# A change to a kernel

A Trainium2 kernel in Tile. Each change is traced through the code before it is run; then its result is given, and at the end why.

## The inputs

From the reference program:

~~~python
D_MODEL = 1024
BATCH = 1
SEQ = 256
DEPTH = 2
GRID_W = 64
CTX_LEN = 256
EPS = 1e-6
ROPE_BASE = 10000.0
N_MOD = 9
N_MOD_CTX_LAST = 5
N_BRANCH = 4
BRANCH_W = 512
FFN_HIDDEN = 2816
MLA_HEADS = 4
MLA_NOPE = 128
MLA_ROPE = 64
MLA_V = 128
MLA_Q_RANK = 256
MLA_KV_RANK = 256
MLA_BLOCK = 128
HY_W = 512
HY_EMB = 33
HY_FILT = 64
HY_SHORT = 3
HY_FAST_PCT = 0.3
HY_SLOW_PCT = 1.5
HY_TARGET = 1e-2
S5_W = 512
S5_H = 16
S5_G = S5_W // S5_H
S5_P = 64
NA_HEADS = 8
NA_DIM = 64
NA_WIN_R = 8
NA_WIN_C = 16
IN_SPLITS = (MLA_KV_RANK, MLA_ROPE, NA_HEADS * NA_DIM, NA_HEADS * NA_DIM, S5_W,
             MLA_Q_RANK, NA_HEADS * NA_DIM, 3 * HY_W, N_BRANCH * D_MODEL)
N_KV_SIDE = 5
N_IN = sum(IN_SPLITS)
N_CTX_COLS = sum(IN_SPLITS[:N_KV_SIDE])
kernel_name = 'hybrid_mla_hyena_s5_natten_block'
~~~

The reference program's inputs, by name, type and shape:

~~~text
x: float32 [1, 256, 1024]
c: float32 [1, 1024]
ctx: float32 [1, 256, 1024]
c_ctx: float32 [1024]
w_mod: float32 [2, 1024, 9216]
b_mod: float32 [2, 9216]
norm_g: float32 [2, 6, 1024]
ffn_w_in: float32 [2, 2, 1024, 5632]
ffn_w_out: float32 [2, 2, 2816, 1024]
w_in: float32 [2, 1024, 8256]
mla_g_q: float32 [2, 256]
mla_g_kv: float32 [2, 256]
mla_w_uq: float32 [2, 256, 4, 192]
mla_w_ukv: float32 [2, 256, 4, 256]
na_rpb: float32 [2, 8, 15, 31]
hy_conv_w: float32 [2, 3, 1536]
hy_conv_b: float32 [2, 1536]
hy_bias: float32 [2, 512]
hy_w1: float32 [2, 33, 64]
hy_b1: float32 [2, 64]
hy_freq1: float32 [2, 64]
hy_w2: float32 [2, 64, 64]
hy_b2: float32 [2, 64]
hy_freq2: float32 [2, 64]
hy_w3: float32 [2, 64, 1024]
s5_lam_re: float32 [2, 2, 32, 64]
s5_lam_im: float32 [2, 2, 32, 64]
s5_log_dt: float32 [2, 2, 32]
s5_b_re: float32 [2, 2, 32, 64, 16]
s5_b_im: float32 [2, 2, 32, 64, 16]
s5_c_re: float32 [2, 2, 32, 16, 64]
s5_c_im: float32 [2, 2, 32, 16, 64]
s5_d: float32 [2, 512]
s5_w_glu: float32 [2, 512, 1024]
s5_b_glu: float32 [2, 1024]
w_branch: float32 [2, 4, 512, 1024]
w_out: float32 [2, 1024, 1024]
~~~

## The kernel

This version passes the check below. Parts that the changes do not touch are left out, as marked.

~~~python
import math
from contextlib import ExitStack
import numpy as np
import concourse.bass as bass
import concourse.tile as tile
from concourse import mybir
from concourse.masks import make_identity
F32 = mybir.dt.float32
F32R = mybir.dt.float32r
BF16 = mybir.dt.bfloat16
AF = mybir.ActivationFunctionType
ALU = mybir.AluOpType
AX = mybir.AxisListType
P = 128
D = 1024
KT = 8
L = 2
NF = 22
NTOK = 512
EPS = 1e-6
EBASE = float(np.float32(np.e))
RMS_D = 32.0
Z_CKV, Z_KR, Z_NK, Z_U, Z_CQ, Z_NQ, Z_HY, Z_GATE = 0, 2, 3, 7, 11, 13, 17, 29
def _rope_swap():
    i = np.arange(64).reshape(2, 2, 16)
    return i[:, ::-1, :].reshape(64)
def _constants():
    f32 = np.float32
# ... lines 29 to 33 left out
    fwd = np.stack([cf, -sf], 0).reshape(2, 2, P, 256).transpose(2, 0, 1, 3)
    inv = np.stack([cf.T, -sf.T], 0).reshape(2, 2, P, 256).transpose(2, 0, 1, 3) / 256.0
# ... lines 36 to 45 left out
    c["decay"] = np.exp(-t01 * deltas).astype(f32).reshape(2, P, 512).transpose(1, 0, 2)
# ... lines 47 to 51 left out
    cos = np.stack([cs, cs], 2).reshape(256, 64).T
    sin = np.stack([-sn, sn], 2).reshape(256, 64).T
# ... lines 54 to 60 left out
    e = np.zeros((4, 32, 16), f32)
    e[:, :16] = np.eye(16)
    c["eye16"] = e.reshape(P, 16)
    return c
NFIN = 6
RAW0 = 16
WPF = 2
OW = 1.0
JB = 8
def layout(i):
    i = {k: np.asarray(v) for k, v in i.items()}
    o = {}
    o["ctx"] = i["ctx"].reshape(2, P, D)
    o["x"] = i["x"].reshape(2, P, D)
# ... lines 75 to 80 stand in the diff
    o["fin"] = i["ffn_w_in"].reshape(L, 2, KT, P, 2, NF, P).transpose(0, 1, 5, 4, 3, 2, 6)
    def outw(w, nk):
        s = w.shape[:-2]
        ns = len(s)
        r = w.reshape(s + (nk, P, 2, 512))
        na = (nk - NFIN) // 2
        a = r[..., : 2 * na, :, :, :].reshape(s + (na, 2, P, 2, 512))
        pre = tuple(range(ns))
        a = a.transpose(pre + (ns + 3, ns, ns + 2, ns + 1, ns + 4))
        b = w.reshape(s + (nk, P, D))[..., nk - NFIN :, :, :]
        return a, b
    o["foa"], o["fob"] = outw(i["ffn_w_out"], NF)
    o["woa"], o["wob"] = outw(i["w_out"], KT)
# ... lines 94 to 100 left out
    o["winf"] = fm.reshape(L, KT, P, 61, P).transpose(0, 3, 2, 1, 4)
    o["winv"] = part(3).reshape(L, 2, 4, P, 2, 256).transpose(0, 4, 1, 3, 2, 5)
    o["gq"] = i["mla_g_q"].reshape(L, 2, P).transpose(0, 2, 1)
    o["gkv"] = i["mla_g_kv"].reshape(L, 2, P).transpose(0, 2, 1)
    uq = i["mla_w_uq"]
    uq = np.concatenate([uq, uq[..., 128 + _rope_swap()]], -1)
    o["wuq"] = uq.reshape(L, 2, P, 2, 2, 256).transpose(0, 3, 2, 1, 4, 5)
    o["wukv"] = i["mla_w_ukv"].reshape(L, 2, P, 2, 2, 256).transpose(0, 3, 2, 1, 4, 5)
# ... lines 109 to 112 left out
    o["rpb"] = i["na_rpb"][:, :, dr, dc].reshape(L, 4, 2, 2, P, 256).transpose(0, 1, 4, 2, 3, 5)
    o["cw"] = i["hy_conv_w"].reshape(L, 3, 12, P).transpose(0, 3, 2, 1)
    o["cb"] = i["hy_conv_b"].reshape(L, 12, P).transpose(0, 2, 1)
    o["hyd"] = i["hy_bias"].reshape(L, 1, 512)
    o["hw1"], o["hw2"], o["hw3"] = i["hy_w1"], i["hy_w2"], i["hy_w3"]
    o["hv"] = np.stack([i["hy_b1"], i["hy_freq1"], i["hy_b2"], i["hy_freq2"]], -1)
    def sp(a):
        return a.reshape(L, 2, 2, 8, 2, 64).transpose(4, 5, 0, 3, 1, 2).reshape(P, 64)
    dt = np.broadcast_to(i["s5_log_dt"][..., None], (L, 2, 32, 64))
    o["s5p"] = np.stack([sp(i["s5_lam_re"]), sp(i["s5_lam_im"]), sp(dt)], 1)
    def bp(a):
        return a.reshape(L, 2, 2, 8, 2, 64, 16).transpose(0, 3, 4, 5, 1, 2, 6)
    def cp(a):
        return a.reshape(L, 2, 2, 8, 2, 16, 64).transpose(0, 3, 4, 6, 1, 2, 5)
    o["s5bc"] = np.stack(
        [bp(i["s5_b_re"]), bp(i["s5_b_im"]), cp(i["s5_c_re"]), cp(i["s5_c_im"])], 4
    ).reshape(L, 8, P, 4, 64)
    d = i["s5_d"].reshape(L, 2, 8, 2, 16)
    d = np.concatenate([d, d], -1)
    o["s5d"] = d.transpose(1, 3, 4, 0, 2).reshape(P, L, 8)
    o["wglu"] = i["s5_w_glu"].reshape(L, 4, P, 2, 4, P).transpose(0, 4, 2, 1, 3, 5)
    o["bglu"] = i["s5_b_glu"].reshape(L, 8, P).transpose(0, 2, 1)
    o["wbr"] = i["w_branch"].reshape(L, 4, 4, P, 4, 256).transpose(0, 1, 4, 3, 2, 5)
    o.update(_constants())
    return {k: np.ascontiguousarray(v) for k, v in o.items()}
def build(tc, A):
    nc = tc.nc
    V, S, G, T = nc.vector, nc.scalar, nc.gpsimd, nc.tensor
    st = ExitStack()
    PS = bass.MemoryType.PSUM
    def pool(stack, name, bufs=1, space=None, side=None):
        if space is None:
            return stack.enter_context(tc.tile_pool(name=name, bufs=bufs, side=side, reuse_waits="tile"))
        return stack.enter_context(tc.tile_pool(name=name, bufs=bufs, space=space))
    def dma(o, i):
        return nc.sync.dma_start(o, i)
    def after(*ins):
        stack = ExitStack()
        for i in ins:
            stack.enter_context(tc.issue_after(i.ins))
        return stack
    with st, tc.manual_schedule(engines={mybir.EngineType.PE}):
        cp = pool(st, "cp")
        hp = pool(st, "hp")
        wp = pool(st, "wp", 3)
        rp = pool(st, "rp", 4)
        sp = pool(st, "sp", 2)
        psa = pool(st, "psa", 4, PS)
        psy = pool(st, "psy", 4, PS)
        dp = pool(st, "dp", 1, bass.MemoryType.DRAM)
        ident = cp.tile([P, P], F32, name="ident")
        make_identity(nc, ident)
        mhalf = cp.tile([P, 4], F32, name="mhalf")
        V.memset(mhalf, -0.5)
        ones = cp.tile([P, 1], F32, name="ones")
# ... lines 168 to 177 left out
        mark = {}
        def wchunk(src, shape, place=None):
            w = rp.tile(shape, F32, tag="raw", name="raw")
            dma(w, src)
            wh = place() if place else wp.tile(shape, F32R, tag="wh", name="wh")
            wl = place() if place else wp.tile(shape, F32R, tag="wl", name="wl")
            mark["wh"] = S.activation(wh, w, AF.Copy)
            mark["wl"] = V.tensor_tensor(wl, w, wh.bitcast(F32), op=ALU.subtract)
            return wh, wl
# ... lines 187 to 192 left out
        def split(hi, lo, src, scale=1.0):
            S.activation(hi, src, AF.Copy, scale=scale)
# ... lines 195 to 198 left out
        def rstd(ss0, ss1, n, w=1):
# ... lines 200 to 205 left out
            mark["pool"] = G.tensor_tensor(r[:, :w], v[:, :w], mhalf[:, :w], op=ALU.pow)
            return r
        md = [cp.tile([P, 2, 72], F32, name=f"md{l}") for l in range(L)]
        ngt = [cp.tile([P, 6, KT], F32, name=f"ng{l}") for l in range(L)]
        bmt = [cp.tile([P, 72], F32, name=f"bm{l}") for l in range(L)]
        for l in range(L):
            dma(ngt[l], A["ng"][l])
            dma(bmt[l], A["bmod"][l])
        def mod_steps(l, js, act, raw=None):
            if callable(act):
                act = act()
            for j in js:
                ss = [1] if l == 1 and j >= 5 else [0, 1]
                for k in range(KT):
                    w = raw() if raw else rp.tile([P, D], F32, tag="raw", name="raw")
# ... lines 221 to 223 left out
                    for s in ss if both else [1]:
# ... lines 225 to 227 left out
                        V.scalar_tensor_tensor(
                            jk, w, 0.5, act[s], op0=ALU.mult, op1=ALU.mult, accum_out=md[l][:, s, c : c + 1]
                        )
                    if not both and (0 in ss or k % 2):
                        s = ss[0]
                        G.tensor_tensor(w, w, act[s], op=ALU.mult)
                        S.activation(w, w, AF.Copy, scale=0.5, accum_out=md[l][:, s, c : c + 1])
                    n = 4 if raw else KT
                    if (k + 1) % n == 0:
                        for s in ss:
                            m = md[l][:, s, c + 1 - n : c + 1]
                            V.tensor_tensor(m, m, bmt[l][:, c + 1 - n : c + 1], op=ALU.add)
                    yield
        def mod_flow(l, js, act, raw=None):
# ... lines 242 to 244 left out
            ws, back = {}, []
            def load(n):
                if n < len(tiles):
                    j, k = tiles[n]
                    ws[n] = raw() if raw else rp.tile([P, D], F32, tag="raw", name="raw")
                    (G.dma_start if raw else dma)(ws[n], A["wmod"][l, j, k])
            def finish():
                while back:
                    back.pop(0)()
            def sums(w, s, c):
                with after(mark["wh"]):
                    S.activation(w, w, AF.Copy, scale=0.5, accum_out=md[l][:, s, c : c + 1])
            def bias(j, ss):
                for s in ss:
                    m = md[l][:, s, j * KT : (j + 1) * KT]
                    V.tensor_tensor(m, m, bmt[l][:, j * KT : (j + 1) * KT], op=ALU.add)
            if raw:
                load(0)
                yield
            for n, (j, k) in enumerate(tiles):
                finish()
                if not raw:
                    load(n)
                c = j * KT + k
                w = ws.pop(n)
                ss = [1] if l == 1 and j >= 5 else [0, 1]
                both = l == 0 and j >= JB
                fast = ss if both else [1]
                slow = [s for s in ss if s not in fast]
                for s in fast:
                    jk = sp.tile([P, D], BF16, tag="sq", name="jk", bufs=1)
                    with after(mark["wl"]):
                        V.scalar_tensor_tensor(
                            jk, w, 0.5, act[s], op0=ALU.mult, op1=ALU.mult, accum_out=md[l][:, s, c : c + 1]
                        )
                for s in slow:
                    G.tensor_tensor(w, w, act[s], op=ALU.mult)
                    back.append(lambda w=w, s=s, c=c: sums(w, s, c))
                if k == KT - 1:
                    back.append(lambda j=j, ss=ss: bias(j, ss))
                if raw:
# ... lines 286 to 291 stand in the diff
        def pre_coeff(l, base, gi, streams):
            a = cp.tile([P, 2, KT], F32, tag="pa", name="pa", bufs=2)
            for s in streams:
                V.scalar_tensor_tensor(
                    a[:, s], md[l][:, s, (base + 1) * KT : (base + 2) * KT], 1.0, ngt[l][:, gi], op0=ALU.add, op1=ALU.mult
                )
                V.tensor_scalar(a[:, s], a[:, s], RMS_D, None, op0=ALU.mult)
            return lambda s, k: (a[:, s, k : k + 1], md[l][:, s, base * KT + k : base * KT + k + 1])
        def gate_rows(l, base, gi, fac, streams):
            gr = cp.tile([P, 2, D], F32, tag="grow", name="grow", bufs=1)
            gc = cp.tile([P, 2, KT], F32, tag="gc", name="gc", bufs=2)
            for s in streams:
                V.scalar_tensor_tensor(
                    gc[:, s], md[l][:, s, (base + 2) * KT : (base + 3) * KT], fac * RMS_D, ngt[l][:, gi], op0=ALU.mult, op1=ALU.mult
                )
            s0, n = streams[0], len(streams)
            ps = psy.tile([P, 512], F32, tag="py", name="psg")
            T.transpose(ps[: n * KT, :P], gc[:, s0:].rearrange("p s k -> p (s k)"), ident)
            gs = sp.tile([P, 512], F32, tag="t", name="gs")[:, :P]
            S.activation(gs[: n * KT], ps[: n * KT, :P], AF.Copy)
            gd = dp.tile([1, 2 * D], F32, tag="gd", name="gd", bufs=2)
            dma(gd[:, : n * D].rearrange("o (k p) -> (o k) p", p=P), gs[: n * KT])
            dma(gr[:, s0:].rearrange("p s d -> p (s d)"), gd[:, : n * D].to_broadcast([P, n * D]))
            return gr
        def new_h():
            hh = hp.tile([P, KT, NTOK], F32R, tag="hh", name="hh")
            hl = hp.tile([P, KT, NTOK], F32R, tag="hl", name="hl")
# ... lines 319 to 322 left out
        def norm_rows(xr, ss):
            r = rstd(ss[:, 0:1], ss[:, 1:2], D)
            xn = [sp.tile([P, 512], F32, tag="xn", name="xn", bufs=4) for _ in range(2)]
            mark["xn"] = V.tensor_scalar(xn[0], xr[:, :512], r[:, :1], None, op0=ALU.mult)
            S.activation(xn[1], xr[:, 512:], AF.Copy, scale=r[:, :1])
            return xn
        def norm_turn(xn, hfs=(0, 1)):
            pts = {}
            for hf in hfs:
                pts[hf] = (psy if hf else psa).tile([P, 512], F32, tag="py" if hf else "pa", name="pt")
# ... lines 333 to 336 left out
        def norm_cols(pts, t, coeff, h, hfs=(0, 1), swap=0):
            s = t // 2
            hh, hl = h
            c = slice(t * P, (t + 1) * P)
            for hf in hfs:
# ... lines 342 to 349 left out
                ks = slice(hf * 4, hf * 4 + 4)
                if hf == swap:
                    V.tensor_copy(hh[:, ks, c], h3)
                else:
                    mark["act"] = S.activation(hh[:, ks, c], h3, AF.Copy)
                mark["dve"] = V.tensor_tensor(hl[:, ks, c], h3, hh[:, ks, c].bitcast(F32), op=ALU.subtract)
        def boundary(m, ys, xr, nxt):
# ... lines 357 to 359 left out
            for d in range(2):
                mark["ssq"] = sumsq(ss, d, ys[d])
                tt.append(sp.tile([P, 512], F32, tag="t", name="tt"))
# ... lines 363 to 365 left out
            for d in range(2):
                dd = slice(d * 512, (d + 1) * 512)
                mark["stt"] = V.scalar_tensor_tensor(xr[:, dd], tt[d], r[:, :1], xr[:, dd], op0=ALU.mult, op1=ALU.add)
# ... lines 369 to 378 left out
            def turn(hfs=(0, 1)):
                if not box:
                    box.append(norm_turn(xn))
                norm_cols(box[0], m, nxt["coeff"], nxt["h"], hfs)
            return turn
        def outproj(lhs, nk, wa, wb, toks, nxt, xpool2, place, step=lambda w: None):
# ... lines 385 to 394 left out
            for d in range(2):
                for m in toks:
                    pl, tg = (psy, "py") if d == 0 else (psa, "pa")
                    ys[m][d] = pl.tile([P, 512], F32, tag=tg, name="y")
                for c in range(na):
                    wh, wl = wchunk(wa[d, c], [P, 2, 512])
                    for j in range(2):
                        for m in toks:
                            om(m, d, 2 * c + j, wh[:, j], wl[:, j])
# ... lines 404 to 406 left out
            for i, m in enumerate(toks):
                xr = (xpool2() if i < 2 else xp).tile([P, D], F32, tag="xr", name="xr", bufs=2)
                dma(xr, nxt["src"][m])
                for d in range(2):
                    dd = slice(d * 512, (d + 1) * 512)
# ... lines 412 to 415 left out
                late.append(boundary(m, ys[m], xr, nxt))
            if nxt["out"] is not None:
                return []
            if len(toks) == 2:
                with after(mark["ssq"], mark["stt"]):
                    late[0]([0])
                with after(mark["xn"]):
# ... lines 423 to 426 left out
        LAT, CTX = slice(256, 512), slice(0, 256)
# ... lines 428 to 435 left out
        def unit(l, i, h, f, ab, cs_all):
            hh, hl = h
            box, done, joint_ = [], {}, [False]
            def run(cs, upto=KT):
                if not box:
                    box.append(wchunk(A["fin"][l, i, f, ab], [P, KT, P]))
                    box.append(None)
# ... lines 443 to 447 left out
                if box[1] is None:
                    box[1] = psa.tile([P, 512], F32, tag="pa", name="pin")
                (wh, wl), ps = box
                mm3(ps[:, c], [(wh[:, k], wl[:, k], hh[:, k, c], hl[:, k, c]) for k in range(k0, upto)], k0 == 0, upto == KT and not (joint and c is LAT))
# ... lines 452 to 455 left out
        def ffn(l, i, h, late, toks, nxt, gp, step, rows, fill, begun=(), xpool2=None):
            g = []
            begun = list(begun)
            cs_all = slice(min(toks) * P, NTOK)
            def new_unit(f, ab):
                return begun.pop(0) if begun else unit(l, i, h, f, ab, cs_all)
            def gate(f, ps):
# ... lines 463 to 468 left out
                g.append((gg[:, 0], gg[:, 1]))
            for f in range(NF):
                u = [new_unit(f, ab) for ab in range(2)]
                if late and f == 0:
                    u2 = [new_unit(1, ab) for ab in range(2)]
                    pss = []
                    def keep(v):
                        def run(cs):
                            ps = v(cs)
                            if cs is CTX:
                                pss.append(ps)
# ... lines 480 to 494 left out
            def lhs(kt, m):
                ms = slice(m * P, (m + 1) * P)
# ... lines 497 to 507 left out
        def act_load():
            a = [xp.tile([P, D], F32, tag="xr", name="act") for _ in range(2)]
            for s in range(2):
                dma(a[s], actd[s].to_broadcast([P, D]))
# ... lines 512 to 516 left out
        def ahead(stack, gp, name, slices):
# ... lines 518 to 521 left out
            gen = s5_tables(E, L - 1, slices, tabd, sds, tq, lambda: psy.tile([P, 512], F32, tag="py", name="pn"))
# ... lines 523 to 533 left out
        def stepper(gens, total, skip=0):
            todo = [g for g, _ in gens]
            rate = sum(c for _, c in gens) / total
            state = {"credit": 0.0, "skip": skip}
            def step(weight):
                if state["skip"]:
                    state["skip"] -= 1
                    return
                state["credit"] += rate * weight
                while todo and state["credit"] > 1e-6:
                    try:
                        next(todo[0])
                        state["credit"] -= 1.0
                    except StopIteration:
                        todo.pop(0)
            return step
        class Gates:
            def __init__(self, stack, name, before=None):
                self.stack, self.name, self.before, self.pools = stack, name, before or {}, []
            def __call__(self, i):
                while len(self.pools) <= i:
                    n = len(self.pools)
                    if n in self.before:
# ... lines 557 to 567 stand in the diff
                V.scalar_tensor_tensor(acf, acg, 1.0, acf, op0=ALU.add, op1=ALU.mult)
                for s in range(2):
                    for hf in range(2):
                        ps = psa.tile([P, 512], F32, tag="pa", name="psr")
                        for j in range(4):
                            T.matmul(
                                ps[:, j * P : (j + 1) * P],
                                lhsT=acf[:, s, hf * 4 + j : hf * 4 + j + 1].to_broadcast([P, P]),
                                rhs=ident,
                                start=True,
                                stop=True,
                            )
                        S.activation(act[s][:, hf * 512 : (hf + 1) * 512], ps, AF.Copy)
                    dma(actd[s], act[s][0:1])
                xs0, xn0, pt0 = {}, {}, {}
                for t in TALL:
                    xs0[t] = tp.tile([P, D], F32, name=f"x0_{t}")
                raw0 = lambda: tp.tile([P, D], F32, tag="raw0", name="raw0", bufs=RAW0)
                ms0 = mod_steps(0, [0], act, raw0)
                pm = [psy.tile([P, 512], F32, tag="py", name="pm1") for _ in range(2)]
                def rows0(t, load=True):
                    if load:
# ... lines 590 to 594 left out
                row = tp.tile([2, D], F32, name="mrow")
                ca = cp.tile([P, 2, KT], F32, tag="pa", name="pa", bufs=2)
                co = lambda s, k: (ca[:, s, k : k + 1], md[0][:, s, k : k + 1])
                h = new_h()
                begun = [unit(0, 0, h, f, ab, slice(0, NTOK)) for f, ab in ((0, 0), (0, 1), (1, 0))]
                late = []
                def ctx_cols(t):
                    norm_cols(norm_turn(xn0[t], [0]), t, co, h, [0])
                    late.append(lambda: norm_cols(norm_turn(xn0[t], [1]), t, co, h, [1], t % 2))
# ... lines 604 to 614 left out
                for hf in range(2):
                    hs = slice(hf * 512, (hf + 1) * 512)
                    kc = slice(KT + hf * 4, KT + hf * 4 + 4)
                    for q in range(4):
                        next(ms0)
                        w = raw0()
                        mark["sp"] = dma(w, A["wm1"][hf, q])
                        for k in range(2):
                            T.matmul(
                                pm[hf][0:2],
                                lhsT=acf[:, :, 2 * q + k],
# ... lines 626 to 637 left out
                    S.activation(row[:, hs], pm[hf][0:2], AF.Copy, scale=0.5)
                    for f in START[4] if hf else ():
                        f()
                    pmt = psy.tile([P, 512], F32, tag="py", name="pmt")
                    for k in range(4):
                        T.transpose(pmt[:, 2 * k : 2 * k + 2], row[:, hs][:, k * P : (k + 1) * P], ident[:2, :2])
                    pmv = pmt[:, :8].rearrange("p (k s) -> p s k", s=2)
                    for s in (1, 0):
                        V.tensor_tensor(md[0][:, s, kc], pmv[:, s], bmt[0][:, kc], op=ALU.add)
                        V.scalar_tensor_tensor(
                            ca[:, s, hf * 4 : hf * 4 + 4], md[0][:, s, kc], 1.0, ngt[0][:, 0, hf * 4 : hf * 4 + 4], op0=ALU.add, op1=ALU.mult
                        )
                        V.tensor_scalar(ca[:, s, hf * 4 : hf * 4 + 4], ca[:, s, hf * 4 : hf * 4 + 4], RMS_D, None, op0=ALU.mult)
                    for t in TLAT:
                        norm_cols(pt0[t], t, co, h, [hf], t % 2)
                for f in START[5]:
# ... lines 654 to 659 stand in the diff
                with tc.high_priority(offset=-300), after(mark["sp"], mark["pool"], mark["dve"]):
                    setup_s5(tc, A, s5d, tp5, dma, cmul)
            gp(1)
            hs = ExitStack()
            hyp = hs.enter_context(tc.tile_pool(name="hym", bufs=1, reuse_waits="tile"))
            def close_hy():
                for _ in hyg:
                    pass
                hs.close()
            gp.before[2] = close_hy
            hyg = hyena_filters(tc, A, hyp, psy, Hd, dma, cp, sp, rp, split)
            def fill0():
                nxt.update(src=xsrc, out=None, keep=TALL, coeff=pre_coeff(0, 3, 2, [0, 1]), h=new_h())
            acts = []
            def acts0():
                if not acts:
# ... lines 676 to 682 stand in the diff
                half[0] += 1
                if half[0] % 2 == 0:
                    with after(mark["sp"], mark["dve"]):
                        next(hyg, None)
            late = ffn(0, 0, h, late, TALL, nxt, gp, step0, lambda: gate_rows(0, 0, 1, 0.5, [0, 1]), fill0, begun)
            h = nxt["h"]
        E = dict(locals())
        for l in range(L):
            last = l == L - 1
            toks = TLAT if last else TALL
            streams = [1] if last else [0, 1]
            nx = dict(src=xd, out=None, keep=toks)
            late = mixer(E, l, h, late, toks, streams, nx)
            h = nx["h"]
            with ExitStack() as fs:
                gp = Gates(fs, f"B{l}")
# ... lines 699 to 701 left out
                else:
# ... lines 703 to 705 left out
                    x1, raw1 = mod_ring(fs, "mrB")
# ... lines 707 to 710 left out
                    st1 = stepper([(mod_flow(0, [8], act1, raw1), 10), (mod_flow(1, [0, 1, 2], act1, raw1), 26)], 48, 4)
                    tg1 = ahead(fs, gp, "s5p", range(0, 3))
# ... lines 713 to 717 left out
            if not last:
                with ExitStack() as fs:
                    gp = Gates(fs, "C")
# ... lines 721 to 723 left out
                    x2, raw2 = mod_ring(fs, "mrC")
                    st2 = stepper([(mod_flow(1, [3, 4, 5, 6, 7, 8], act_load, raw2), 50)], 54, 4)
                    tg2 = ahead(fs, gp, "s5q", range(3, 8))
# ... lines 727 to 736 left out
    V.tensor_scalar(q, q, 0.25, None, op0=ALU.mult)
    V.tensor_tensor(z, q, q, op=ALU.mult)
# ... lines 739 to 741 left out
        V.scalar_tensor_tensor(s, s, k, z, op0=ALU.add, op1=ALU.mult)
    V.scalar_tensor_tensor(s, s, 1.0, q, op0=ALU.add, op1=ALU.mult)
    V.tensor_scalar(c, z, -1.0 / 3628800.0, None, op0=ALU.mult)
    for k in (1.0 / 40320.0, -1.0 / 720.0, 1.0 / 24.0, -0.5):
        V.scalar_tensor_tensor(c, c, k, z, op0=ALU.add, op1=ALU.mult)
    for _ in range(2):
        V.tensor_tensor(z, s, s, op=ALU.mult)
        V.scalar_tensor_tensor(s, c, 1.0, s, op0=ALU.add, op1=ALU.mult)
        V.tensor_scalar(s, s, 2.0, None, op0=ALU.mult)
        V.tensor_scalar(c, z, -2.0, None, op0=ALU.mult)
def reduce2pi(V, n, r, ang):
# ... lines 753 to 755 left out
    c2 = float(np.float32(np.round((two_pi - c1) * 2.0**20) / 2.0**20))
    c3 = float(np.float32(two_pi - c1 - c2))
    V.tensor_scalar(n, ang, float(np.float32(1.0 / two_pi)), magic, op0=ALU.mult, op1=ALU.add)
# ... lines 759 to 762 left out
def hyena_filters(tc, A, hp, psy, Hd, dma, cp, sp, rp, split):
    nc = tc.nc
    V, S, T = nc.vector, nc.scalar, nc.tensor
    zft = hp.tile([33, 256], F32, name="zft")
    dma(zft, A["zft"])
    raw = rp.tile([P, D], F32, tag="raw", name="raw")
    dma(raw, A["dftf"].rearrange("p a b k -> p (a b k)"))
    dft = cp.tile([P, 2, D], F32R, tag="grow", name="dft0", bufs=1)
    split(dft[:, 0], dft[:, 1], raw)
    dft = dft.rearrange("p w (a b k) -> p w a b k", a=2, b=2)
    dec = hp.tile([P, 2, 512], F32, name="dec0")
    dma(dec, A["decay"])
    for l in range(L):
        hv = hp.tile([64, 4], F32, tag="hv", name="hv")
        dma(hv, A["hv"][l])
        w1 = hp.tile([33, 64], F32, tag="w1", name="w1")
        dma(w1, A["hw1"][l])
        w2 = hp.tile([64, 64], F32, tag="w2", name="w2")
        dma(w2, A["hw2"][l])
        raw = rp.tile([P, D], F32, tag="raw", name="raw")
        dma(raw[0:64], A["hw3"][l])
        w3 = hp.tile([P, D], F32R, tag="w3", name="w3")
        w3l = hp.tile([P, D], F32R, tag="w3l", name="w3l")
        nc.gpsimd.memset(w3l[64:128].bitcast(F32), 0.0)
        for r in (slice(0, 64), slice(64, 128)):
            S.activation(w3[r], raw[0:64], AF.Copy)
        V.tensor_tensor(w3l[0:64], raw[0:64], w3[0:64].bitcast(F32), op=ALU.subtract)
        hyd = hp.tile([1, 512], F32, tag="hyd", name="hyd")
# ... lines 791 to 794 left out
        for i, w in enumerate((w1, w2)):
            ps = psy.tile([P, 512], F32, tag="py", name="psm")
            T.matmul(ps[:64, :256], lhsT=w, rhs=cur, start=True, stop=True)
            a = hp.tile([64, 256], F32, tag="a", name="a")
            n = hp.tile([64, 256], F32, tag="n", name="n")
# ... lines 800 to 804 left out
            cur = hp.tile([64, 256], F32, tag="cur", name="cur")
# ... lines 806 to 808 left out
        c2 = hp.tile([P, 256], F32R, tag="c2", name="c2")
        S.activation(c2[0:64], cur, AF.Copy)
        V.tensor_tensor(c2[64:128], cur, c2[0:64].bitcast(F32), op=ALU.subtract)
        fsd = []
        for nt in range(2):
            f12 = []
            for j in range(2):
                ps = psy.tile([P, 512], F32, tag="py", name="psm")
                c = slice(nt * P, (nt + 1) * P)
                js = slice(j * 512, (j + 1) * 512)
                T.matmul(ps, lhsT=c2[:, c], rhs=w3[:, js], start=True, stop=False)
                T.matmul(ps, lhsT=c2[:, c], rhs=w3l[:, js], start=False, stop=True)
                f = hp.tile([P, 512], F32, tag="f12", name="f12", bufs=2)
                V.tensor_tensor(f, ps, dec[:, nt], op=ALU.mult)
# ... lines 823 to 829 stand in the diff
                hi = hp.tile([P, 512], F32R, tag="sh", name="sh", bufs=4)
                lw = sp.tile([P, 512], F32R, tag="xn", name="sl", bufs=4)
                split(hi, lw, su)
                pair.append((hi, lw))
            fsd.append(pair)
            yield
        yield
        for ri in range(2):
            for kt in range(2):
                ps = psy.tile([P, 512], F32, tag="py", name="psm")
                for nt in range(2):
                    c = slice(kt * P, (kt + 1) * P)
                    for i, (a, b) in enumerate(((0, 0), (0, 1), (1, 0))):
# ... lines 843 to 849 left out
                H = hp.tile([P, 512], F32, tag="f12", name="H", bufs=2)
                S.activation(H, ps, AF.Copy)
# ... lines 852 to 861 left out
def setup_s5(tc, A, s5d, tp, dma, cmul):
    nc = tc.nc
    V, S, G = nc.vector, nc.scalar, nc.gpsimd
    C = L * 32
    tab = tp.tile([P, C, S5_TAB], F32, name="s5tab")
    t5 = s5_views(tab)
    kr, ki, r8 = (t5[k] for k in ("kr", "ki", "r8"))
    pw = [tp.tile([P, C, 9], F32, name=f"s5pw{i}") for i in range(2)]
    tl = lambda n: tp.tile([P, C], F32, name="s5s_" + n)
    prm = tp.tile([P, 3, C], F32, name="s5s_prm")
# ... lines 872 to 879 left out
    V.tensor_tensor(a, re, dt, op=ALU.mult)
    V.tensor_tensor(b, im, dt, op=ALU.mult)
# ... lines 882 to 884 left out
    sincos(V, tp, "s5", [P, C], b, sn, cm)
    lr, li, l1 = (tl(n) for n in ("lr", "li", "l1"))
    V.tensor_tensor(li, er, sn, op=ALU.mult)
    V.tensor_tensor(l1, er, cm, op=ALU.mult)
    V.tensor_tensor(lr, l1, er, op=ALU.add)
    V.tensor_scalar(t, er, -1.0, None, op0=ALU.add)
    V.tensor_tensor(l1, l1, t, op=ALU.add)
    den = tl("den")
    V.tensor_tensor(den, re, re, op=ALU.mult)
    V.tensor_tensor(t, im, im, op=ALU.mult)
    V.tensor_tensor(den, den, t, op=ALU.add)
    V.reciprocal(den, den)
    V.tensor_tensor(t, l1, re, op=ALU.mult)
    V.tensor_tensor(u, li, im, op=ALU.mult)
    V.tensor_tensor(t, t, u, op=ALU.add)
    V.tensor_tensor(kr, t, den, op=ALU.mult)
    V.tensor_tensor(t, li, re, op=ALU.mult)
    V.tensor_tensor(u, l1, im, op=ALU.mult)
    V.tensor_tensor(t, t, u, op=ALU.subtract)
    V.tensor_tensor(ki, t, den, op=ALU.mult)
    V.tensor_tensor(r8, er, er, op=ALU.mult)
    V.tensor_tensor(r8, r8, r8, op=ALU.mult)
    V.tensor_tensor(r8, r8, r8, op=ALU.mult)
    def powers(tr, ti, zr, zi, n):
# ... lines 909 to 912 left out
        tmp = tp.tile([P, C, 4], F32, tag="s5pt", name="s5pt")
        cr, ci = zr, zi
        for w in (2, 4, 8):
            nr = tp.tile([P, C], F32, tag="s5nr", name="s5nr", bufs=2)
            ni = tp.tile([P, C], F32, tag="s5ni", name="s5ni", bufs=2)
            cmul(G, nr, ni, cr, ci, cr, ci, tmp[:, :, 0])
            cr, ci = nr, ni
            if w < 8:
                bc = lambda x: x.unsqueeze(2).to_broadcast([P, C, w])
# ... lines 922 to 944 left out
    V.tensor_scalar(one_s, cm, 1.0, None, op0=ALU.add)
    cr, ci = one_s, sn
    for _ in range(3):
        nr = tp.tile([P, C], F32, tag="s5nr", name="s5nr", bufs=2)
        ni = tp.tile([P, C], F32, tag="s5ni", name="s5ni", bufs=2)
# ... lines 950 to 979 left out
def s5_tables(E, l, slices, tabd, sds, tp, py):
    A, cmul, ident = E["A"], E["cmul"], E["ident"]
    nc = E["tc"].nc
    V, S, G, T = nc.vector, nc.scalar, nc.gpsimd, nc.tensor
    dma = G.dma_start
    d5 = tp.tile([P, L, 8], F32, name="d5t")
    dma(d5, A["s5d"])
    eye = tp.tile([P, 16], F32, name="eyet")
    dma(eye, A["eye16"])
    bk = lambda t, n: t.unsqueeze(3).to_broadcast([P, 4, n, 16])
    bh = lambda t, n: t.unsqueeze(2).to_broadcast([P, 4, n, 16])
    b8 = lambda t: t.unsqueeze(3).to_broadcast([P, 4, 8, 8])
    b1 = lambda t: t.unsqueeze(2).to_broadcast([P, 4, 8, 8])
    scratch = lambda: E["sp"].tile([P, 512], F32, tag="t", name="t4")
    sync = nc.sync.dma_start
    def first(sl):
        s5t = tp.tile([P, 4, S5_TAB], F32, tag="s5t", name="s5t")
        sync(s5t, E["s5d"][l][:, sl * 4 : sl * 4 + 4])
        prm = tp.tile([P, 5, 4, 16], F32, tag="prm", name="prm")
# ... lines 999 to 1002 left out
    def toeplitz(sl):
        tz = tp.tile([P, 4, P], F32, tag="tz", name="tz")
# ... lines 1005 to 1012 left out
    for i, sl in enumerate(slices):
        late[0]()
        rin = tp.tile([P, S5_IN], F32, tag="rin", name="rin")
        vvt = tp.tile([P, 1152], F32, tag="vvt", name="vvt")
# ... lines 1017 to 1019 left out
        tmp = tp.tile([P, 4, 9, 16], F32, tag="tmp", name="tmp")
        bbt = tp.tile([P, 144], F32, tag="bb", name="bb")
        G.memset(bbt[:, 128:144], 0.0)
        bb = bbt[:, 0:128].rearrange("p (r x h) -> p r x h", r=2, x=4)
        h16 = lambda t: t.unsqueeze(2).to_broadcast([P, 4, 16])
# ... lines 1025 to 1033 left out
        for d in range(2):
            S.activation(
                dec[:, d], s5["r8"][:, 2 * d : 2 * d + 2].unsqueeze(1).unsqueeze(3).to_broadcast([P, 2, 2, 64]), AF.Copy
# ... lines 1037 to 1044 left out
        wt = tp.tile([P, 2, 4, 8, 16], F32, tag="wt", name="wt")
        wr, wi, br_, bi = bk(s5["wr"], 8), bk(s5["wi"], 8), bh(bb[:, 0], 8), bh(bb[:, 1], 8)
        for part in range(2):
# ... lines 1048 to 1051 left out
            with E["after"](E["mark"]["wl"]):
# ... lines 1053 to 1057 left out
        for ri in range(2):
            ps = py()
            for x in range(4):
                T.transpose(ps[:, x * P : (x + 1) * P], wt[:, ri, x], ident)
            S.activation(o["W"][:, ri], ps, AF.Copy)
        S.dma_start(tabd[0][:, sl], rin)
        pk = py()
        for d in range(2):
            for ri in range(2):
                for q in range(4):
                    e, g2 = q // 2, q % 2
                    rows = slice(g2 * 64, g2 * 64 + 64)
# ... lines 1070 to 1077 left out
        strip = tp.tile([P, 240], F32, tag="strip", name="strip")
        S.activation(strip[:, 0:128], pk[:, 128:256], AF.Copy)
        S.activation(strip[:, 128:240], pk[:, 16:128], AF.Copy)
# ... lines 1081 to 1085 left out
        late = [
            lambda sl=sl, strip=strip: strips(sl, strip),
            lambda sl=sl, box=box: box.append(toeplitz(sl)),
# ... lines 1089 to 1099 left out
        self.gen, self.at, self.cond, self.done = gen, 0.0, None, False
# ... lines 1101 to 1107 left out
        while not all(x.done for x in lanes):
# ... lines 1109 to 1119 left out
def mixer(E, l, h, late, toks, streams, nx):
    tc, A = E["tc"], E["A"]
    nc = tc.nc
    V, S, G, T = nc.vector, nc.scalar, nc.gpsimd, nc.tensor
    pool, dma = E["pool"], E["dma"]
    cp, sp, dp, psa, psy = E["cp"], E["sp"], E["dp"], E["psa"], E["psy"]
# ... lines 1126 to 1129 left out
    NA = slice(lo, NTOK)
    FULL = slice(0, NTOK)
# ... lines 1132 to 1134 left out
    def pa():
        return psa.tile([P, 512], F32, tag="pa", name="pm")
    def py():
        return psy.tile([P, 512], F32, tag="py", name="pn")
    def zunit(ti, full=False):
        box = []
        def run(cs=None):
            if not box:
                box.append(wchunk(A["winf"][l, ti], [P, KT, P]))
                box.append(pa())
# ... lines 1145 to 1159 left out
    def zfine(ti, cs):
        W = wchunk(A["winf"][l, ti], [P, KT, P])
        ps = pa()
# ... lines 1163 to 1165 left out
    with ms:
# ... lines 1167 to 1175 left out
        def gates_early(n):
            for j in range(KT):
# ... lines 1178 to 1180 left out
                early.append(tg)
                yield UNIT / 4 * nf, 0
        def merge(n, br, post=lambda j: None):
            for jp in range(4):
                tgs = []
                for jj in range(2):
                    if early and n == 2:
                        tgs.append(early[jp * 2 + jj])
# ... lines 1189 to 1192 left out
                    tgs.append(tg[:, NA])
                    yield UNIT / 4 * nf, 0
                wb = wchunk(A["wbr"][l, n, jp], [P, 4, 256])
                for jj in range(2):
                    j, tg = jp * 2 + jj, tgs[jj]
                    pp = pa()
                    js = slice(jj * P, (jj + 1) * P)
# ... lines 1200 to 1215 left out
        def fill_lane():
            udv = ud.rearrange("(s h) g c -> g h s c", h=16)
            for q in range(4):
                ps = yield from zfine(Z_U + q, FULL)
                u = sp.tile([P, 8, 64], F32, tag="t", name="u")
                S.activation(u, ps.rearrange("p (c s) -> p s c", s=8), AF.Copy)
# ... lines 1222 to 1235 left out
        def softmax(ps, nk, pool_, tag, bufs=2):
# ... lines 1237 to 1245 left out
        def turned(pr, nk, pool_):
            pt = py()
# ... lines 1248 to 1250 left out
            S.activation(ptS[:, :nk], pt[:, :nk], AF.Copy)
            return ptS
        with ExitStack() as as_:
# ... lines 1254 to 1265 left out
            def roped(ps, cs, scale):
                o = sp.tile([P, NTOK], F32, tag="t", name="ro")
                if cs.start == 0:
                    S.activation(o[0:64, 0:256], ps[0:64, 0:256], AF.Copy, scale=scale)
# ... lines 1270 to 1274 left out
            def stacked(o, hq, src, cs, scale=1.0):
                a, b = (slice(0, 64), slice(64, 128))[:: -1 if hq else 1]
                S.activation(o[a, cs], src, AF.Copy, scale=scale)
                V.scalar_tensor_tensor(o[b, cs], src, scale, o[a, cs].bitcast(F32), op0=ALU.mult, op1=ALU.subtract)
            def squares(pss, cs):
                ck, sqs = [], []
                for ps in pss:
                    c = ap.tile([P, NTOK], F32, tag="pts", name="ck", bufs=2)
                    S.activation(c[:, cs], ps[:, cs], AF.Copy)
                    q = sp.tile([P, NTOK], F32, tag="h3", name="t")
                    S.activation(q[:, cs], ps[:, cs], AF.Square)
                    ck.append(c)
                    sqs.append(q)
                return ck, sqs
            def sums(sqs, t0):
                pss = py()
# ... lines 1291 to 1294 left out
                S.activation(sv[:, t0:4], pss[:, t0:4], AF.Copy)
                return rstd(sv[:, t0:4], None, 256, 4 - t0)
            def normed(ck, r, t0, gvec):
                cs = slice(t0 * P, NTOK)
                prb = py()
                for t in range(t0, 4):
                    T.matmul(
                        prb[:, t * P : (t + 1) * P],
                        lhsT=r[:, t - t0 : t - t0 + 1].to_broadcast([P, P]),
# ... lines 1304 to 1308 left out
                for i in range(2):
# ... lines 1310 to 1312 left out
                    res.append((hi, lw))
                return res
            gt = E["cp"].tile([P, 2, D], F32R, tag="grow", name="grow", bufs=1).rearrange("p a (b c) -> p (a b) c", b=2)
            krd, krl, qs = gt[:, 0], gt[:, 1], gt[:, 2:4]
            first = []
            def keep(v):
                def run(cs):
                    ps = v(cs)
                    if cs is E["CTX"]:
                        first.append(ps)
                        if len(first) == 2:
                            first.extend(squares(first, FULL))
                        if len(first) == 5:
                            kr = roped(ps, FULL, 1.0)
                            for o in (slice(0, 64), slice(64, 128)):
                                S.activation(krd[o], kr, AF.Copy)
# ... lines 1329 to 1331 left out
            def mla():
# ... lines 1333 to 1345 left out
                for hp_ in range(2):
# ... lines 1347 to 1349 left out
                    for hq in range(2):
                        ps = pa()
                        mm3(ps, [(wkv[0][:, k, hq, 0:128], wkv[1][:, k, hq, 0:128], ckvn[k][0], ckvn[k][1]) for k in range(2)])
                        kn.append([ap.tile([P, NTOK], F32R, tag="kn", name="kn", bufs=4) for _ in range(2)])
                        split(*kn[hq], ps)
                        yield UNIT / 4, 0
                    for hq in range(2):
                        for part in range(2):
# ... lines 1358 to 1363 left out
                            if part == 0:
                                qn.append([sp.tile([P, NTOK], F32R, tag="xn", name="qn", bufs=4) for _ in range(2)])
# ... lines 1366 to 1532 left out
        with ExitStack() as hs:
            yp = pool(hs, f"yp{l}")
            dfts = []
            for name in ("dftf", "dfti"):
                raw = E["rp"].tile([P, D], F32, tag="raw", name="raw")
# ... lines 1538 to 1563 left out
            sT = [
                yp.tile([P, 4, 512], F32R, name="sT"),
                E["cp"].tile([P, 2, D], F32R, tag="grow", name="sTl", bufs=1).rearrange("p a (b c) -> p (a b) c", b=2),
            ]
            x0 = []
            def hy_in():
                t0 = lo // P
                def turn(i, v):
                    ps = py()
                    for t in sorted(toks):
                        T.transpose(ps[:, t * P : (t + 1) * P], v[:, t * P : (t + 1) * P], ident)
                    c = slice(i * P, (i + 1) * P)
                    split(sT[0][:, t0:4, c], sT[1][:, t0:4, c], ps[:, NA].rearrange("p (t c) -> p t c", c=P))
# ... lines 1577 to 1677 left out
    tc, A, dp, dma, cmul = E["tc"], E["A"], E["dp"], E["dma"], E["cmul"]
    sp, ident, wchunk, mm3, split = E["sp"], E["ident"], E["wchunk"], E["mm3"], E["split"]
    nc = tc.nc
    V, S, G, T = nc.vector, nc.scalar, nc.gpsimd, nc.tensor
# ... lines 1682 to 1693 left out
    V.tensor_scalar(bgh, bgh, 0.5, None, op0=ALU.mult)
# ... lines 1695 to 1795 left out
        at = lambda ri, x: (x // 2) * 256 + ri * 128 + (x % 2) * 64
# ... lines 1797 to 1813 left out
        V.tensor_tensor(xq, xq, tv, op=ALU.add)
# ... lines 1815 to 1978 left out
    A = {}
    for name, a in arrays.items():
        A[name] = nc.dram_tensor(name, a.shape, mybir.dt.from_np(a.dtype), kind="ExternalInput").ap()
# ... lines 1982 to 1986 left out
~~~

## The check

Each version is built for the chip and then run in the instruction-level simulator with its race detector on. The run must end, and the outputs must be finite and agree with the reference within bounds. A version can fail by a data race, a semaphore race, a deadlock, NaN or inf, wrong values, a read of memory that it has not written, or a refusal by the build. The simulator fills memory that was never written with NaN and refuses most reads of bytes that still belong to an earlier tile. Tile gives a tile its slot at its first write; tiles of one tag take their slots in the order in which the code first writes them, while other ready work may be reordered; a deadlock over slots is found when the kernel is built.

## Change 1, to the kernel above

~~~diff
--- before.py
+++ after.py
@@ -75,6 +75,12 @@
     o["cc"] = np.stack([i["c_ctx"], i["c"][0]])
     o["wmod"] = i["w_mod"].reshape(L, D, 9, KT, P).transpose(0, 2, 3, 4, 1)
     o["wm1"] = i["w_mod"][0, :, D : 2 * D].reshape(4, 2, P, 2, 512).transpose(3, 0, 2, 1, 4).reshape(2, 4, P, D)
+    o["wmn"] = i["w_mod"][0, :, 5 * D : 8 * D].reshape(KT, P, 3, D).transpose(2, 0, 1, 3)
+    sel = np.zeros((P, 8), np.float32)
+    for q in range(4):
+        for s in range(2):
+            sel[32 * q + s, q * 2 + s] = 0.5
+    o["sel"] = sel
     o["ccf"] = o["cc"].reshape(2, KT, P).transpose(2, 0, 1)
     o["bmod"] = i["b_mod"].reshape(L, 72, P).transpose(0, 2, 1)
     o["ng"] = i["norm_g"].reshape(L, 6, KT, P).transpose(0, 3, 1, 2)
@@ -286,6 +292,54 @@
                     load(n + 1)
                 yield
             finish()
+        def mod_pe(tp):
+            sel = tp.tile([P, 8], F32, name="sel")
+            dma(sel, A["sel"])
+            acw = tp.tile([P, KT, 16, 2], F32, name="acw")
+            S.activation(acw, acf.rearrange("p s k -> p k s").unsqueeze(2).to_broadcast([P, KT, 16, 2]), AF.Copy)
+            acw = acw.rearrange("p k i s -> p k (i s)")
+            ws = {}
+            def load(n):
+                if n < 3 * KT:
+                    ws[n] = rp.tile([P, D], F32, tag="raw", name="raw")
+                    dma(ws[n], A["wmn"][n // KT, n % KT])
+            def turn(j, row):
+                pmt = psy.tile([P, 512], F32, tag="py", name="pmt")
+                for b in range(2):
+                    T.matmul(pmt[:, 8 * b : 8 * b + 8], lhsT=row[:, b * P : (b + 1) * P], rhs=sel, start=True, stop=True)
+                jc = slice((5 + j) * KT, (6 + j) * KT)
+                for s in range(2):
+                    V.tensor_tensor(
+                        md[0][:, s, jc].rearrange("p (c b) -> p c b", b=2),
+                        pmt[:, 0:16].rearrange("p (b c s) -> p s c b", b=2, s=2)[:, s],
+                        bmt[0][:, jc].rearrange("p (c b) -> p c b", b=2),
+                        op=ALU.add,
+                    )
+            load(0)
+            yield
+            back = []
+            for n in range(3 * KT):
+                j, k = n // KT, n % KT
+                load(n + 1)
+                w = ws.pop(n)
+                if k == 0:
+                    if back:
+                        turn(*back.pop())
+                    row = tp.tile([P, 256], F32, tag="mrow", name="mrow")
+                ps = psy.tile([P, 512], F32, tag="py", name="psm")[:, :256]
+                for c in range(4):
+                    T.matmul(
+                        ps[32 * c : 32 * c + 32], lhsT=acw[:, k], rhs=w[:, c * 256 : (c + 1) * 256], start=True, stop=True
+                    )
+                with after(mark["wl"]):
+                    if k == 0:
+                        V.tensor_copy(row, ps)
+                    else:
+                        V.tensor_tensor(row, row, ps, op=ALU.add)
+                if k == KT - 1:
+                    back.append((j, row))
+                yield
+            turn(*back.pop())
         def mod_ring(stack, name):
             q = pool(stack, name)
             return lambda: q, lambda: q.tile([P, D], F32, tag="xr", name="mraw", bufs=2)
@@ -557,11 +611,11 @@
                         self.before[n]()
                     self.pools.append(pool(self.stack, f"gp{self.name}{n}"))
                 return self.pools[i]
+        acf = cp.tile([P, 2, KT], F32, name="acf")
         with ExitStack() as fs:
             with ExitStack() as s0:
                 tp = pool(s0, "start")
                 act = [tp.tile([P, D], F32, name=f"act{s}") for s in range(2)]
-                acf = tp.tile([P, 2, KT], F32, name="acf")
                 dma(acf, A["ccf"])
                 acg = tp.tile([P, 2, KT], F32, name="acg")
                 S.activation(acg, acf, AF.Tanh, scale=0.5)
@@ -654,6 +708,7 @@
                     f()
             nxt = {}
             gp = Gates(fs, "A")
+            mq = pool(fs, "mq")
             gp(0)
             with ExitStack() as s1:
                 tp5 = pool(s1, "s5s")
@@ -676,7 +731,7 @@
                     with after(mark["sp"]):
                         acts.extend(act_load())
                 return acts
-            st0 = stepper([(mod_flow(0, [2, 3, 4, 5, 6, 7], acts0), 49)], 50, 10)
+            st0 = stepper([(mod_flow(0, [2, 3, 4], acts0), 25), (mod_pe(mq), 25)], 50, 10)
             half = [0]
             def step0(w):
                 st0(w)
@@ -823,7 +878,7 @@
                 f12.append(f)
             pair = []
             for op in (ALU.add, ALU.subtract):
-                su = hp.tile([P, 512], F32, tag="su", name="su", bufs=1)
+                su = sp.tile([P, 512], F32, tag="t", name="su")
                 V.tensor_tensor(su, f12[0], f12[1], op=op)
                 if nt == 0 and op == ALU.add:
                     V.tensor_tensor(su[0:1], su[0:1], hyd, op=ALU.add)
~~~

### Trace

1. Hunks in order.
- layout: new arrays `wmn` [3, 8, 128, 1024] and `sel` [128, 8], where row 32q+s, column 2q+s is 0.5.
- `mod_pe`: new generator. It uses pool `mq` (`sel`, `acw`, `row`), `rp` tag "raw", `psy` tag "py" on TensorE, and writes `md[0]` for j = 5, 6, 7.
- `acf` moves from pool `start` to `cp`, 64 bytes.
- `mq` is opened on `fs` before `gp(0)`.
- `st0`: `mod_flow` keeps j = 2, 3, 4; `mod_pe` follows; credits 25 + 25 over 50, skip 10.
- `su` moves from the hyena pool to `sp` tag "t".

2. Is the matmul's index algebra right? `wmn[j, k][p, d]` is `w_mod[0, k*128+p, (5+j)*1024+d]`. `acf[p, s, k]` is feature k*128+p of stream s. `acw[:, k]` is [128, 32] with column i*2+s, so row 32c+s of `ps` is the dot product for column c*256+col. First trip j=0, k=0: c=0 fills partitions 0-31, c=3 fills 96-127, 256 fp32 columns, 1 KiB of one bank. k=0 copies into `row`, k=1..7 add. The sum is correct.

3. Does `turn` put it in the right place? With lhsT = `row[:, b*128:...]` and rhs = `sel`, pmt column 8b+2q+s is 0.5 times the value at d = q*256+b*128+m, which is chunk 2q+b. The target view "(c b)" has index 2c+b, and the source view "(b c s)" has 8b+2c+s. They agree. The 0.5 matches the other paths, since `acf` is (tanh+1)*c, twice the silu. Bias `bmt[0][:, jc]` has the same indexing. Values close.

4. Are the new operands legal? Each of a trip's four matmuls writes its own 32-partition quadrant with start=True. The Trainium skill's PSUM page says a first matmul clears bits per bank and written quadrant, so c=1 does not disturb c=0, and nothing accumulates in PSUM here. The `tensor_tensor` on `row` and `ps` has one PSUM input. `sel` and `row` are written whole before `turn` reads them: all 128 rows of `row` come from the 32-wide repeats. No unwritten bytes are read.

5. Is `row` reused safely at j=1? At n=8, `turn(*back.pop())` is traced before the new `row` tile, and its matmuls are the last readers. The single slot is released by them. Closed. `acf`: `mod_pe` runs long after `start` has closed, and the move to `cp` keeps it in a pool that stays open.

6. `su` in "t": written by VectorE, read by `split`, and dead before the generator's `yield`. `tt` pairs and `gs` in that tag feed VectorE or DMA in the printed lines. No held slot is seen. Space: `mq` holds 32+1024+1024 bytes and `cp` gains 64, against 2048 removed with `su`; the total cannot be formed.

7. "raw" ring of 4: `load(n + 1)` keeps one tile across a yield, so at most two belong to `mod_pe` while `wchunk` passes one at a time. They are freed by matmuls already traced on TensorE by the next step. Closed.

8. When do the trips of `mod_pe` run? The pair sums to 50 over total 50, so rate is 1 credit per unit of weight, after ten skipped calls. `mod_flow` yields 24 times; its StopIteration costs no credit. `mod_pe` yields 25 times and then needs a little credit for the last `turn`. So, at weight 1 per call, `mod_flow` takes calls 11 to 34, `mod_pe` begins at call 35, and its last yield is at call 59.

9. What calls are there? `ffn` traces 22*2 = 44 units. `outproj` takes a `step` argument whose default is a no-op, and `OW = 1.0` is its apparent weight. With nk = 22, na = (22-6)/2 = 8 chunks for each of two halves d, 16 in all. 44 + 16 = 60, less 10 skipped, is 50, the constant in `stepper`. The exact call lines are left out, but units alone give 44-10 = 34 of weight, under the 48 yields that the old generator needs to fill `md[0]` before it is read. So calls 45 to 60 lie in `outproj`, and `mod_pe` trips n = 9 to 23 fall there.

10. What holds `psy` at that time? It has 4 slots, all under the single tag "py". In `outproj`, `for d in range(2): for m in toks: pl, tg = (psy, "py") if d == 0 else (psa, "pa")`, and stage A passes `TALL`, so four tiles `ys[m][0]` take all four psy slots at the first chunk's matmuls. The other four banks go to `ys[m][1]` from psa. They are read only in `boundary(m, ys[m], xr, nxt)`, after both halves' chunks.

11. Did the old stage have a "py" user inside `outproj`? The old `mod_flow` uses only VectorE, GpSimd and ScalarE, with no PSUM. `hyg` does use psy, but `gp.before[2] = close_hy` drains it when gate pool 2 opens, which is tied to the gate results made in the units. So the old stepper could run through `outproj` without a bank.

12. Follow a step in the first half of `outproj`, call about 46. `ps = psy.tile([P, 512], F32, tag="py", name="psm")` gets its first write from `T.matmul(ps[32 * c : 32 * c + 32], ...)`. All four "py" slots belong to `ys[m][0]`. That matmul must wait for a release, and the release needs `boundary`, which needs the remaining chunks of d=0 and all of d=1. Those are TensorE instructions traced later.

13. Could TensorE run them first? `tc.manual_schedule(engines={mybir.EngineType.PE})` covers the whole build, so TensorE keeps code order. The later matmuls stand behind the blocked one, and it stands behind them through the slot. This is a cycle on every schedule. If only late calls in d=1 occurred, the same holding of psy would apply, because `ys[m][0]` is not freed between halves. The final `turn` with its `pmt` tile meets the same wall.

14. Could `outproj` free banks earlier by splitting tokens? The printed line `(xpool2() if i < 2 else xp)` serves more than two tokens, with `bufs=2` in each pool, which fits four at once. The `len(toks) == 2` branch fits the last layer. The call itself is left out.

15. Weighing. The arithmetic, quadrant writes and lifetimes close. Space cannot be decided. The leading fault is a slot cycle on "py": TensorE's code order places `mod_pe` matmuls between the `outproj` matmuls while four accumulators own all of psy. The build would find it before any run. The remaining doubt is that the `step` calls of `outproj` are not printed. The forecast is a deadlock found at build.

Verdict before the run: it deadlocks (chance of passing: 23 in 100).

### Result

The version deadlocked.

~~~text
DeadlockException: Deadlock detected!
Tile psm_2841 (needed by I-2842, InstMatmult from kernel.py::331) is waiting for a slot of tag 'py' of pool 'psy' (bufs=4); all of that tag's slots are held by y_2805, y_2806, y_2807, y_2808.
Tile raw_2923 (needed by I-2924, InstDMACopy from kernel.py::154) is waiting for a slot of tag 'raw' (without tag= or offset=, a tile's tag is its name) of pool 'rp' (bufs=4); all of that tag's slots are held by raw_2784, raw_2839, raw_2877, raw_2915.
If the tiles on a line above must be live at the same time, raise bufs= for their tag or give some of them another tag.
  line 2038, in kernel: with tile.TileContext(nc, schedule_with_timeline_sim=True) as tc:
~~~

## Trying a fix

Steps 12 and 13 found it: `psm_2841` is a `mod_pe` trip, and `y_2805` to `y_2808` are `ys[m][0]`. The `rp` line follows: blocked trips keep four `raw` tiles. All PSUM trips must precede `outproj`; a smaller stepper total keeps the order of the `md[0]` writes.

~~~diff
--- before.py
+++ after.py
@@ -732,5 +732,5 @@
                         acts.extend(act_load())
                 return acts
-            st0 = stepper([(mod_flow(0, [2, 3, 4], acts0), 25), (mod_pe(mq), 25)], 50, 10)
+            st0 = stepper([(mod_flow(0, [2, 3, 4], acts0), 25), (mod_pe(mq), 25)], 25, 10)
             half = [0]
             def step0(w):
~~~

At weight 1 the rate becomes 2: calls 11 to 35 supply 50 credits, 49 for the yields and one that reaches the last `turn`. If all 44 units step, nine calls remain before `outproj`. Every `md[0]` write moves earlier, and `skip` is unchanged. Two trips per call press harder on `raw` and `py`, but each trip's matmuls and adds free them. Left-out call lines, and values never yet run, are the remaining risks. Chance of passing: 77 in 100.

The patched version passed the check.

The run shows that `mod_pe` can keep its "py" tiles at the doubled pace; that it then ends before `outproj` rests on the count of calls. It was not run on a chip. The patch cures the fault and gives up the overlap of those trips with `outproj`. "Every `md[0]` write moves earlier" is too strong: the first trip of `mod_flow` stays at call 11. "must precede `outproj`" holds only for trips on "py": no `ys` tile takes a slot of `psa` until `d` = 1. Call weights, and which tiles hold "raw", were guessed from left-out lines.

## Why change 1 failed

A tile's slot is free only after its last access, read or write, and an engine under `manual_schedule` keeps code order. So a TensorE instruction may not wait for a slot whose release needs TensorE instructions traced after it. The code puts TensorE under `manual_schedule`, and the message names the waiting matmul and the tiles that hold the slots. Before the change the paced generator took no PSUM tile, so its steps could fall anywhere in `outproj`.

On a chip. The build stops while the instructions are being ordered, so no program exists and nothing reaches a chip.

The trace in hindsight. The forecast was right. Steps 10, 12 and 13 decided it. The recount of steps 8 and 9 agrees: with weight 1, `mod_pe` starts at call 35, n = 9 falls on call 45, and n = 23 on call 59. Step 11 is false in "uses only VectorE, GpSimd and ScalarE": `mod_flow` also loads through `dma`, the sync queue; its "no PSUM" stands. Steps 9 and 12 rested on unprinted `step` calls; the message settles that a "psm" matmul waits while the y tiles hold "py". The "Closed" of step 7 is false: it rested on matmuls that the slot cycle kept from running, and the message shows all four "raw" slots held. The space doubt of step 6 is settled by the patched version, which changes no tile.

To carry over. When a paced generator on a manually ordered engine gains tiles of a shared tag, count at which calls its steps fall and check that the tag then has a slot that is free or whose release needs nothing that the engine runs later.
